# A change to a kernel

A Trainium2 kernel in Tile. Each change is traced through the code before it is run; then its result is given, and at the end why.

## The inputs

From the reference program:

~~~python
D_MODEL = 1024
BATCH = 1
SEQ = 512
DEPTH = 2
GRID_W = 64
CTX_LEN = 256
N_MIXERS = 3
EPS = 1e-6
POOL_WINDOWS = (2, 4, 8, 16)
POOL_GROUPS = 4
POOL_GW = D_MODEL // POOL_GROUPS
HEAD_DIM = 128
N_HEADS = D_MODEL // HEAD_DIM
N_KV_HEADS = N_HEADS // 2
QKV_WIDTH = (N_HEADS + 2 * N_KV_HEADS) * HEAD_DIM
ROPE_BASE = 10000.0
Q_BLOCK = 128
CHUNK = 128
GMLP_HALF = 2 * D_MODEL
GMLP_GROUPS = 8
GMLP_GW = GMLP_HALF // GMLP_GROUPS
D_FF = 4 * D_MODEL
kernel_name = "hybrid_pool_gqa_gmlp_dit_block"
_drawn_inputs = setup_inputs
def setup_inputs(seed: int = 0) -> dict:
    key = jax.random.key(seed)
    ks = jax.random.split(key, 24)
    f32 = jnp.float32
    D = D_MODEL
    nP, nA, nG = n_layers_of(0), n_layers_of(1), n_layers_of(2)
    def nrm(k, shape, s):
        return jax.random.normal(k, shape, f32) * s
    return {
        "x": nrm(ks[0], (BATCH, SEQ, D), 1.0),
        "c": nrm(ks[1], (BATCH, D), 1.0),
        "ctx": nrm(ks[2], (BATCH, CTX_LEN, D), 1.0),
        "c_ctx": nrm(ks[3], (D,), 1.0),
        "ada_w": nrm(ks[4], (DEPTH, D, 6 * D), 0.5 * D ** -0.5),
        "ada_b": nrm(ks[5], (DEPTH, 6 * D), 0.02),
        "norm_g": 1.0 + nrm(ks[6], (DEPTH, 2, D), 0.02),
        "mlp_w1": nrm(ks[7], (DEPTH, D, D_FF), D ** -0.5),
        "mlp_w2": nrm(ks[8], (DEPTH, D_FF, D), D_FF ** -0.5),
        "pool_w": nrm(ks[9], (nP, POOL_GROUPS, POOL_GW, POOL_GW), POOL_GW ** -0.5),
        "pool_scale": 1.0 + nrm(ks[10], (nP, D), 0.02),
        "attn_w_qkv": nrm(ks[11], (nA, D, QKV_WIDTH), D ** -0.5),
        "attn_w_o": nrm(ks[12], (nA, N_HEADS * HEAD_DIM, D), (N_HEADS * HEAD_DIM) ** -0.5),
        "attn_q_g": 1.0 + nrm(ks[13], (nA, HEAD_DIM), 0.02),
        "attn_k_g": 1.0 + nrm(ks[14], (nA, HEAD_DIM), 0.02),
        "gm_w_in": nrm(ks[15], (nG, D, 2 * GMLP_HALF), D ** -0.5),
        "gm_ln_g": 1.0 + nrm(ks[16], (nG, GMLP_HALF), 0.02),
        "gm_ln_b": nrm(ks[17], (nG, GMLP_HALF), 0.02),
        "gm_ws": nrm(ks[18], (nG, GMLP_GROUPS, CHUNK, CHUNK), CHUNK ** -0.5),
        "gm_bs": nrm(ks[19], (nG, GMLP_GROUPS, CHUNK), 0.02),
        "gm_w_out": nrm(ks[20], (nG, GMLP_HALF, D), GMLP_HALF ** -0.5),
        "final_g": 1.0 + nrm(ks[21], (D,), 0.02),
    }
def setup_inputs(seed=0):
    import zlib
    import numpy as np
    out = dict(_drawn_inputs(seed))
    spreads = {}
    factors = {'ctx': 5.938,
     'norm_g': 4.136,
     'pool_scale': 8.0,
     'attn_q_g': 26.809,
     'attn_k_g': 28.134,
     'final_g': 7.471}
    for name, (base, spread) in spreads.items():
        noise = np.random.default_rng([zlib.crc32(name.encode()), seed]).standard_normal(out[name].shape)
        drawn = base * np.exp(spread * noise) if base else spread * noise
        out[name] = __import__('jax').numpy.asarray(drawn.astype(out[name].dtype))
    for name, factor in factors.items():
        out[name] = (out[name] * factor).astype(out[name].dtype)
    return out
~~~

## The kernel

This version passes the check below. Parts that the changes do not touch are left out, as marked.

~~~python
import math
from contextlib import ExitStack
import concourse.bass as bass
import concourse.tile as tile
from concourse import mybir
from concourse._compat import with_exitstack
F32 = mybir.dt.float32
F32R = mybir.dt.float32r
AF = mybir.ActivationFunctionType
ALU = mybir.AluOpType
AX = mybir.AxisListType
P = 128
D = 1024
KT = D // P
SEQ = 512
CTX = 256
T = SEQ + CTX
FF = 4096
CH = 256
NCH = FF // CH
HD = 128
NH = 8
NKV = 4
EPS = 1e-6
WINDOWS = (2, 4, 8, 16)
PAD = 8
PADW = PAD + SEQ + PAD + CTX + PAD
LAT0 = PAD
CTX0 = PAD + SEQ + PAD
GRID_W = 64
PASSES = ((0, 0), (0, 1), (1, 0))
CG = 4
ADA_1 = (0, 2, 4, 5, 6, 1, 7, 3, 8, 9, 10, 11)
STRASSEN_FROM = (5, 4)
@with_exitstack
def dit_block_kernel(ctx: ExitStack, tc: tile.TileContext, xT, cols, adab, adaw, w1, w2, wqkv, wo,
                     poolw, gvec, rope, edge, eye, out):
    nc = tc.nc
    act, dve, pool, pe = nc.scalar, nc.vector, nc.gpsimd, nc.tensor
    def sb(stack, name, bufs):
        return stack.enter_context(tc.tile_pool(name=name, bufs=bufs))
    const = sb(ctx, "const", 1)
    big = sb(ctx, "big", 1)
    wp = sb(ctx, "wp", 4)
    ap_ = sb(ctx, "ap", 2)
    rp = sb(ctx, "rp", 2)
    sc = sb(ctx, "sc", 4)
    sm = sb(ctx, "sm", 4)
    mc = sb(ctx, "mc", 5)
    raws = sb(ctx, "raws", 2)
    mm, aux = (ctx.enter_context(tc.tile_pool(name=n, bufs=b, space=bass.MemoryType.PSUM))
               for n, b in (("mm", 2), ("aux", 4)))
    scope = ExitStack()
    praws = sb(scope, "praws", 7)
    pp = sb(scope, "pp", 1)
    accp, rbp = (sb(scope, "ss", 2), "ss"), (rp, "r")
    uid = [0]
    def new(p, shape, dt, tag, bufs=None):
        uid[0] += 1
        kw = {"bufs": bufs} if bufs else {}
        return p.tile(shape, dt, tag=tag, name=f"{tag}{uid[0]}", **kw)
    def ps_mm():
        return new(mm, [P, 1024], F32, "mm")
    def ps_aux():
        return new(aux, [P, 512], F32, "aux")
    def hilo(hi, lo, src, lo_eng=dve):
        act.activation(hi, src, AF.Copy)
        lo_eng.tensor_tensor(lo, src, hi.bitcast(F32), op=ALU.subtract)
    ident = const.tile([P, P], F32, tag="ident", name="ident")
    nc.sync.dma_start(ident, eye)
    pcol = const.tile([P, 8, KT], F32, tag="pcol", name="pcol")
    nc.sync.dma_start(pcol, cols)
    h_lat = big.tile([P, KT, SEQ], F32, tag="h_lat", name="h_lat")
    h_ctx = big.tile([P, KT, CTX], F32, tag="h_ctx", name="h_ctx")
    praw = (praws, [P, 1024], F32, "praw")
    ada_acc = ada_r = None
    early = []
    for k in range(0, KT, 2):
        nc.sync.dma_start(h_lat[:, k : k + 2], xT[:, k : k + 2, :SEQ])
        nc.sync.dma_start(h_ctx[:, k : k + 2], xT[:, k : k + 2, SEQ:])
        early.append(new(*praw))
        nc.sync.dma_start(early[-1], adaw[0, 2, k // 2])
    bcol = pp.tile([P, 2, 48], F32, tag="bcol", name="bcol")
    nc.sync.dma_start(bcol, adab)
    edges = pp.tile([P, 4, 2, PAD], F32, tag="edges", name="edges")
    nc.sync.dma_start(edges, edge)
    ones_r = const.tile([P, P], F32R, tag="ones", name="ones")
    one = new(sm, [P, P], F32, "dg", 2)
    dve.memset(one, 1.0)
    act.activation(ones_r, one, AF.Copy)
    ones = ones_r.bitcast(F32)
    neghalf = const.tile([P, 8], F32, tag="neghalf", name="neghalf")
    pool.memset(neghalf, -0.5)
    mod = [const.tile([P, 48, 2], F32, tag=f"mod{i}", name=f"mod{i}") for i in range(2)]
    dve.tensor_copy(mod[1], bcol[:, 1].unsqueeze(2).to_broadcast([P, 48, 2]))
    am = [[const.tile([P, KT, 2], F32, tag=f"am{i}{j}", name=f"am{i}{j}") for j in range(2)] for i in range(2)]
    gp = const.tile([P, KT, 2], F32, tag="gp", name="gp")
    s_f = const.tile([P, KT, 2], F32, tag="s_f", name="s_f")
    cc = pcol[:, 6:8, :].rearrange("p s k -> p k s")
    th = new(sm, [P, KT, 2], F32, "sm16", 2)
    act.activation(th, cc, AF.Tanh, scale=0.5)
    th2 = new(sm, [P, KT, 2], F32, "sm16", 2)
    dve.scalar_tensor_tensor(th2, th, 1.0, cc, op0=ALU.add, op1=ALU.mult)
    dve.tensor_scalar(s_f, th2, 0.5, None, op0=ALU.mult)
    s_w = new(pp, [P, KT, P // CG], F32, "s_w")
    dve.memset(s_w, 0.0)
    dve.tensor_copy(s_w[:, :, :2], s_f)
    def load_w(src, lo_eng=dve, ring=None, raw=None):
        t = new(wp, [P, 2, 1024], F32R, "w")
        if raw is None:
            raw = new(*(ring or (raws, [P, 1024], F32, "raw")))
            nc.sync.dma_start(raw, src)
        hilo(t[:, 0], t[:, 1], raw, lo_eng)
        return t
    def a_scale(i, j, k0, k1):
        ns = 1 if i and j else 2
        g = pcol[:, 2 * i + j, k0:k1].unsqueeze(2).to_broadcast([P, k1 - k0, ns])
        s = (1 + 3 * j) * 8
        dve.scalar_tensor_tensor(am[i][j][:, k0:k1, :ns], mod[i][:, s + k0 : s + k1, :ns], 1.0, g, op0=ALU.add, op1=ALU.mult)
    def ada_done(i, b):
        k0 = 4 * (b % 2)
        if b // 2 in (1, 4):
            a_scale(i, b // 2 // 3, k0, k0 + 4)
        if i == 0 and b // 2 == 2:
            g = pcol[:, 4, k0 : k0 + 4].unsqueeze(2).to_broadcast([P, 4, 2])
            dve.tensor_tensor(gp[:, k0 : k0 + 4], mod[0][:, 16 + k0 : 20 + k0], g, op=ALU.mult)
    def ada0_block(b):
        ps = ps_aux()
        for u in range(4):
            if early:
                t = early.pop(0)
            else:
                t = new(*praw)
                nc.sync.dma_start(t, adaw[0, b, u])
            for kk in range(2):
                kt = 2 * u + kk
                o = kt % CG * (P // CG)
                pe.matmul(ps[o : o + P // CG, :512], s_w[:, kt], t[:, kk * 512 : kk * 512 + 512],
                          start=kt < CG, stop=kt >= KT - CG)
        row = new(sc, [P, 512], F32, "sc")
        act.activation(row, ps[:, :512], AF.Copy)
        pt = ps_aux()
        for c in range(4):
            pe.transpose(pt[:, c * P : c * P + P], row[:, c * P : c * P + P], ident)
        tmp = new(sm, [P, 4, 2], F32, "sm8")
        sums = pt.rearrange("p (c j s) -> p c s j", c=4, j=CG)[:, :, :2]
        dve.tensor_reduce(tmp, sums, axis=AX.X, op=ALU.add)
        bias = bcol[:, 0, 4 * b : 4 * b + 4].unsqueeze(2).to_broadcast([P, 4, 2])
        dve.tensor_tensor(mod[0][:, 4 * b : 4 * b + 4], tmp, bias, op=ALU.add)
        ada_done(0, b)
    def ada1_block(b):
        streams = (0, 1) if b < 4 else (0,)
        acc = ada_acc
        for u in range(4):
            t = new(*praw)
            nc.sync.dma_start(t, adaw[1, b, u])
            for kk in range(2):
                w = t[:, kk * 512 : kk * 512 + 512]
                kt = 2 * u + kk
                for s in streams:
                    scal = s_f[:, kt, s : s + 1]
                    if kt == 0:
                        dve.tensor_scalar(acc[:, s], w, scal, None, op0=ALU.mult)
                    else:
                        dve.scalar_tensor_tensor(acc[:, s], w, scal, acc[:, s], op0=ALU.mult, op1=ALU.add)
        yield
        rows = []
        for s in streams:
            r = ada_r
            hilo(r[0], r[1], acc[:, s])
            ps = ps_aux()
            for x in range(2):
                pe.matmul(ps, ones_r, r[x], start=x == 0, stop=x == 1)
            row = new(sc, [1, 512], F32, "sc")
            act.activation(row, ps[:1], AF.Copy)
            rows.append(row)
        yield
        for s, row in zip(streams, rows):
            pt = ps_aux()
            for c in range(4):
                pe.transpose(pt[:, c : c + 1], row[:, c * P : c * P + P], ident[:1, :1])
            x = mod[1][:, 4 * b : 4 * b + 4, s]
            dve.tensor_tensor(x, pt[:, :4], x, op=ALU.add)
        ada_done(1, b)
    def hs(k0, k1, c0, n):
        if c0 < SEQ:
            return h_lat[:, k0:k1, c0 : c0 + n]
        return h_ctx[:, k0:k1, c0 - SEQ : c0 - SEQ + n]
    def new_m(name, ctx_too=True):
        parts = [[big.tile([P, KT, SEQ], F32R, tag=t, name=f"{name}_{t}") for t in ("m_hi", "m_lo")]]
        if ctx_too:
            parts.append([[mc.tile([P, 4, CTX], F32R, tag="mc", name=f"{name}_c{x}{i}") for i in range(2)] for x in range(2)])
        return parts
    def ms(m, x, k, c0, n):
        if c0 < SEQ:
            return m[0][x][:, k, c0 : c0 + n]
        k0, k = (k.start // 4, slice(k.start % 4, (k.stop - 1) % 4 + 1)) if isinstance(k, slice) else (k // 4, k % 4)
        return m[1][x][k0][:, k, c0 - SEQ : c0 - SEQ + n]
    def squares(acc, k, w, c0, n, place=None):
        if acc is None:
            acc = new(accp[0], [P, w, n], F32, accp[1]) if place is None else place
            act.activation(acc, hs(k, k + w, c0, n), AF.Square)
        else:
            sq = new(sc, [P, w, n], F32, "sc")
            act.activation(sq, hs(k, k + w, c0, n), AF.Square)
            dve.tensor_tensor(acc, acc, sq, op=ALU.add)
        return acc
    def all_squares(c0, n, place=None, k1=KT):
        acc, w = None, 512 // n if place is None else place.shape[1]
        for k in range(0, k1, w):
            acc = squares(acc, k, w, c0, n, place)
        return acc
    def spread_rstd(n, accs, bank=None):
        m = n // P
        ps, o = (ps_aux(), 256) if bank else (ps_mm(), 512)
        sums = [acc[:, j] for acc in accs for j in range(acc.shape[1])]
        for i in range(m):
            for j, x in enumerate(sums):
                pe.matmul(ps[:, i : i + 1], x[:, i * P : i * P + P], ones[:, :1], start=j == 0, stop=j == len(sums) - 1)
        var = new(sm, [P, m], F32, "sm8")
        dve.tensor_scalar(var, ps[:, :m], 1.0 / D, EPS, op0=ALU.mult, op1=ALU.add)
        rr = new(sm, [P, m], F32, "sm8")
        pool.tensor_tensor(rr, var, neghalf[:, :m], op=ALU.pow)
        for i in range(m):
            dg = new(sm, [P, P], F32, "dg", 2)
            dve.tensor_scalar(dg, ident, rr[:, i : i + 1], None, op0=ALU.mult)
            pe.matmul(ps[:, o + i * P : o + i * P + P], ones, dg, start=True, stop=True)
        return ps[:, o : o + n]
    def rstd(c0, n, acc=None, place=None, bank=None):
        ps = spread_rstd(n, [all_squares(c0, n) if acc is None else acc], bank)
        rb = new(rbp[0], [P, n], F32, rbp[1]) if place is None else place
        act.activation(rb, ps, AF.Copy)
        return rb
    def modulated(i, j, ranges, m, ctx_eng=dve):
        for k in range(0, KT, 2):
            for c0, n, rb in ranges:
                s = 0 if c0 < SEQ else 1
                w = 512 // n
                for k0 in range(k, k + 2, w):
                    t = new(sc, [P, w, n], F32, "sc")
                    (ctx_eng if s else dve).tensor_tensor(t, hs(k0, k0 + w, c0, n), rb.unsqueeze(1).to_broadcast([P, w, n]), op=ALU.mult)
                    for x in range(w):
                        a, b = am[i][j][:, k0 + x, s : s + 1], mod[i][:, 24 * j + k0 + x, s : s + 1]
                        if (k0 + x) % 2 == 0:
                            act.activation(t[:, x], t[:, x], AF.Identity, scale=a, bias=b)
                        else:
                            dve.tensor_scalar(t[:, x], t[:, x], a, b, op0=ALU.mult, op1=ALU.add)
                    hilo(ms(m, 0, slice(k0, k0 + w), c0, n), ms(m, 1, slice(k0, k0 + w), c0, n), t)
            yield
    def norm_steps(i, j, c0, n, m, acc=None, place=None, bank=None):
        rb = rstd(c0, n, acc, place, bank)
        yield
        yield from modulated(i, j, [(c0, n, rb)], m)
    def step(steps):
        while steps:
            try:
                next(steps[0])
                return
            except StopIteration:
                steps.pop(0)
    def run(*steps):
        steps = list(steps)
        while steps:
            step(steps)
    def add_gated(dt, ps, gate, c0, n):
        s = 0 if c0 < SEQ else 1
        h = hs(dt, dt + 1, c0, n)[:, 0]
        dve.scalar_tensor_tensor(h, ps, gate[:, dt, s : s + 1], h, op0=ALU.mult, op1=ALU.add)
    def blocks_of(ranges):
        for c0, n in ranges:
            while n > 0:
                k = min(n, 512 - c0 % 512)
                yield c0, k
                c0, n = c0 + k, n - k
    def m1_chunk(ws, outs, m, groups):
        n = max(c + n for rs in groups for c, n in rs)
        pss = []
        for _ in range(0, len(ws), 1024 // n):
            ps = ps_mm()
            pss.extend(ps[:, i * n : i * n + n] for i in range(1024 // n))
        for ranges in groups:
            for w, ps in zip(ws, pss):
                for k in range(KT):
                    for wx in range(2):
                        lhs = w[:, wx, k * P : k * P + P]
                        for ax in range(2 - wx):
                            for c0, cn in blocks_of(ranges):
                                pe.matmul(ps[:, c0 : c0 + cn], lhs, ms(m, ax, k, c0, cn),
                                          start=k + wx + ax == 0, stop=k == KT - 1 and wx == 1)
        for a, ps in zip(outs, pss):
            r = new(rp, [P, T], F32, "r")[:, :n]
            act.activation(r, ps, AF.Relu)
            hi = a[:, 0, :n]
            act.activation(hi, r, AF.Square)
            act.activation(r, r, AF.Square)
            dve.tensor_tensor(a[:, 1, :n], r, hi.bitcast(F32), op=ALU.subtract)
    def strassen_inputs(m, xs, tmp, cuts):
        def quarter(i, j):
            return [m[0][x][:, 4 * i : 4 * i + 4, 256 * j : 256 * j + 256] for x in range(2)]
        def total(dst, a, b, op):
            s, e = (new(tmp[0], [P, 4, 256], F32, tmp[1]) for _ in range(2))
            for o, x, eng in ((s, 0, dve), (e, 1, pool)):
                eng.tensor_tensor(o, a[x].bitcast(F32), b[x].bitcast(F32), op=op)
            dve.tensor_tensor(s, s, e, op=ALU.add)
            hilo(dst[0], dst[1], s)
        b11, b12, b21, b22 = (quarter(i, j) for i in range(2) for j in range(2))
        b7, b6, b1 = ([t[:, x] for x in range(2)] for t in xs)
        sums = ((b7, b21, b22, ALU.add), (b6, b11, b12, ALU.add), (b1, b11, b22, ALU.add),
                (b12, b12, b22, ALU.subtract), (b21, b21, b11, ALU.subtract))
        def steps(todo):
            for x in todo:
                total(*x)
                yield
        return (b22, b12, b21, b11, b7, b6, b1), [steps(sums[i:j]) for i, j in zip((0,) + cuts, cuts + (5,))]
    def m1_strassen(raw, inputs, a, op, m=None):
        op = op()
        a11, a12, a21, a22 = (raw[:, i, 512 * j : 512 * j + 512] for i in range(2) for j in range(2))
        ps, px, py = ps_mm(), ps_aux(), ps_aux()
        places = [ps[:, i * 256 : i * 256 + 256] for i in range(4)] + [px[:, :256], px[:, 256:], py[:, :256]]
        parts = [(a11, a12, ALU.add, -1), (a11, None, None, 1), (a22, None, None, 1), (a21, a22, ALU.add, -1),
                 (a12, a22, ALU.subtract, 1), (a21, a11, ALU.subtract, 1), (a11, a22, ALU.add, 1)]
        if m:
            parts += [(a12, None, None, 1), (a21, None, None, 1)]
        got = []
        for n, (x, y, how, sign) in enumerate(parts):
            w = op(n)
            got.append(w)
            if y is not None:
                t = new(sc, [P, 512], F32, "sc")
                pool.tensor_tensor(t, x, y, op=how)
                x = t
            if sign > 0:
                hilo(w[:, 0], w[:, 1], x, pool if n == 6 else dve)
            else:
                act.activation(w[:, 0], x, AF.Copy, scale=-1.0)
# ... lines 336 to 352 left out
        todo = [(c, c, 1, 5), (d, d, 0, 7)]
        if m:
            pc = ps_aux()
            for t, ws in enumerate(((got[1], got[7]), (got[8], got[2]))):
                for k in range(KT):
                    for wx in range(2):
                        for ax in range(2 - wx):
                            pe.matmul(pc[:, t * 256 : t * 256 + 256], ws[k // 4][:, wx, k % 4 * P : k % 4 * P + P],
                                      ms(m, ax, k, SEQ, CTX), start=k + wx + ax == 0, stop=k == KT - 1 and wx == 1)
            todo.append((new(sc, [P, 2, 256], F32, "sc"), pc.rearrange("p (q n) -> p q n", q=2), 2, 6))
        for r, src, o, stride in todo:
            hi, lo = (blocks[:, o + x : o + x + stride + 1 : stride] for x in (0, 3))
            act.activation(r, src, AF.Relu)
            act.activation(hi, r, AF.Square)
            act.activation(r, r, AF.Square)
            dve.tensor_tensor(lo, r, hi.bitcast(F32), op=ALU.subtract)
    beside = []
    def m2_chunk(ws, a, gate, ranges, side=None, start=(), at=6, each=None):
        blocks = list(blocks_of(ranges))
        for dt in range(KT):
            if dt in (4, 7):
                step(beside)
            if side is not None:
                if dt == at:
                    side.extend(start)
                step(side)
            if dt % 4 < 2:
                ps = ps_mm()
                places = [ps[:, c0 % SEQ + i * SEQ : c0 % SEQ + i * SEQ + n] for i, (c0, n) in enumerate(blocks)]
            else:
                places = [ps_aux()[:, :n] for _, n in blocks]
            for t in range(2):
                for wx in range(2):
                    lhs = ws[t][:, wx, dt * P : dt * P + P]
                    for ax in range(2 - wx):
                        for ps, (c0, n) in zip(places, blocks):
                            pe.matmul(ps, lhs, a[:, t, ax, c0 : c0 + n], start=t + wx + ax == 0,
                                      stop=t == 1 and wx == 1)
            for ps, (c0, n) in zip(places, blocks):
                add_gated(dt, ps, gate, c0, n)
            if each:
                each(dt)
    def mlp(i, m, total, last, first=None, between=None, ahead=None, strassen=None):
        gate = mod[i][:, 40:48]
        prev, acts, sides = None, [], []
        for c in range(NCH):
            w2s = ()
            if prev is not None and 5 <= c < NCH - 1:
                w2s = [load_w(w2[i, 2 * c - 2 + t]) for t in range(2)]
            if not acts:
                several = 2 if first and c == 0 else 1
                acts = [new(ap_, [P, 2, 2, T], F32R, "act") for _ in range(several)]
                if strassen and c > 1 and c >= strassen[0]:
                    raw = strassen[2]()
                    for t in range(2):
                        nc.sync.dma_start(raw[:, t], w1[i, 2 * c + t])
                    m1_strassen(raw, inputs, acts[0], strassen[3], m if total > SEQ else None)
                    ws = ()
                else:
                    ws = [load_w(w1[i, 2 * c + t]) for t in range(2 * several)]
                outs = [a[:, t] for a in acts for t in range(2)]
                if not ws:
                    pass
                elif several > 1:
                    m1_chunk(ws, outs, m, first)
                else:
                    for t in range(2):
                        m1_chunk(ws[t : t + 1], outs[t : t + 1], m, [[(0, total)]])
            a = acts.pop(0)
            if between:
                between(c)
            if c == NCH - 1:
                break
            if strassen and c == 1:
                strassen = strassen(m)
                inputs, sides = strassen[1]
            if prev is not None:
                side = [sides.pop(0)] if sides else []
                m2_chunk(w2s or [load_w(w2[i, 2 * c - 2 + t]) for t in range(2)], prev, gate, [(0, total)], side)
                run(*side)
            prev = a
        wa, wb = ([load_w(w2[i, 2 * c + t]) for t in range(2)] for c in (NCH - 2, NCH - 1))
        (rng, each, after), rest = last[0], last[1:]
        m2_chunk(wa, prev, gate, [rng])
        m2_chunk(wb, a, gate, [rng], each=each)
        side = []
        m2_chunk(wa, prev, gate, [(rest[0][0][0], sum(r[1] for r, _, _ in rest))], side, [after], 2)
        if ahead:
            ahead()
        after = ()
        for n, (rng, each, then) in enumerate(rest):
            m2_chunk(wb, a, gate, [rng], side, after, each=each)
            after = [then]
        run(*side)
        return after
    rbs = [rstd(0, SEQ), rstd(SEQ, CTX)]
    for b in (2, 3, 0, 1):
        ada0_block(b)
    rest = const.tile([P, KT, 2], F32, tag="rest", name="rest")
    for k in (0, 4):
        dve.tensor_tensor(rest[:, k : k + 4], mod[0][:, k : k + 4], mod[0][:, k : k + 4], op=ALU.subtract)
    pw = new(wp, [P, 2, 1024], F32, "w")
    nc.sync.dma_start(pw, poolw.rearrange("p (g n) -> p g n", g=2))
    for b in (4, 5):
        ada0_block(b)
    segs = ((0, 0, SEQ, LAT0), (1, SEQ, CTX, CTX0))
    accs = [None, None]
    for g in range(4):
        win = WINDOWS[g]
        if g < 2:
            buf = new(ap_, [P, 2, 2, PADW], F32, "act")
        else:
            buf = big.tile([P, 4096], F32, tag=("m_hi", "m_lo")[g - 2], name=f"pool{g}")
            buf = buf[:, : 4 * PADW].rearrange("p (i k n) -> p i k n", i=2, k=2)
        if g < 3:
            parts, engs = (slice(0, 2),), (dve,)
            ping = [new(pp, [P, 2, PADW], F32, "ping", 2) if g else buf[:, 1]]
        else:
            parts, engs = (slice(0, 1), slice(1, 2)), (dve, pool)
            ping = [new(mc, [P, 1, 1024], F32, "mc")[:, :, :PADW] for _ in range(2)]
        for z in (0, PAD + SEQ, PADW - PAD):
            pool.memset(buf[:, 0, :, z : z + PAD], 0.0)
        for kk in range(2):
            k = 2 * g + kk
            for s, c0, n, p0 in segs:
                dve.tensor_tensor(buf[:, 0, kk, p0 : p0 + n], hs(k, k + 1, c0, n)[:, 0], rbs[s], op=ALU.mult)
        places = [None] * 2
        for part, eng, pg in zip(parts, engs, ping):
            w = part.stop - part.start
            a = cur = buf[:, 0, part]
            free = [pg, buf[:, 1, part]]
            lo_, hi_ = 0, PADW
            for lv in range(g + 1):
                nxt = free[lv % 2]
                l, r = (1, 0) if lv == 0 else (2 ** (lv - 1), 2 ** (lv - 1))
                lo_, hi_ = lo_ + l, hi_ - r
                eng.tensor_tensor(nxt[:, :, lo_:hi_], cur[:, :, lo_ - l : hi_ - l], cur[:, :, lo_ + r : hi_ + r], op=ALU.add)
                cur = nxt
            for s, c0, n, p0 in segs:
                for e in range(2):
                    v = cur[:, :, p0 + e * (n - PAD) : p0 + e * (n - PAD) + PAD]
                    dve.tensor_tensor(v, v, edges[:, g, e].unsqueeze(1).to_broadcast([P, w, PAD]), op=ALU.mult)
            for s, c0, n, p0 in segs:
                v = cur[:, :, p0 : p0 + n]
                dve.scalar_tensor_tensor(v, v, 1.0 / win, a[:, :, p0 : p0 + n], op0=ALU.mult, op1=ALU.subtract)
                for kk in range(w):
                    k = 2 * g + part.start + kk
                    act.activation(v[:, kk], v[:, kk], AF.Identity, scale=am[0][0][:, k, s : s + 1], bias=rest[:, k, s : s + 1])
            for kk in range(w):
                places[part.start + kk] = cur[:, kk]
        for d in range(2):
            ps = ps_mm()
            for kc in range(2):
                o = (g % 2) * 512 + kc * 256 + d * P
                for s, c0, n, p0 in segs:
                    pe.matmul(ps[:, c0 : c0 + n], pw[:, g // 2, o : o + P], places[kc][:, p0 : p0 + n],
                              start=kc == 0, stop=kc == 1)
            for s, c0, n, p0 in segs:
                add_gated(2 * g + d, ps[:, c0 : c0 + n], gp, c0, n)
                accs[s] = squares(accs[s], 2 * g + d, 1, c0, n)
        if g in (1, 2):
            ada0_block((6, 8)[g - 1])
    rbs = [rstd(0, SEQ, accs[0]), rstd(SEQ, CTX, accs[1])]
    for b in (7, 9):
        ada0_block(b)
    m = new_m("m")
    run(modulated(0, 1, [(0, SEQ, rbs[0]), (SEQ, CTX, rbs[1])], m, pool))
    def between0(c):
        if c == 0:
            ada0_block(10)
            ada0_block(11)
        if 2 <= c < 14:
            beside.append(ada1_block(ADA_1[c - 2]))
            step(beside)
    parts = {}
    def lazy_m(name, ctx_too):
        if name not in parts:
            parts[name] = new_m(name, ctx_too)
        return parts[name]
    spot = {}
    def to_attn(c0, n):
        def place():
            if c0 not in spot:
                if c0 == SEQ:
                    spot[c0] = new(mc, [P, 2, 2, n], F32, "mc")
                else:
                    t = new(ap_, [P, 4, 2, n], F32, "act")
                    spot[0], spot[256] = t[:, :2], t[:, 2:]
            return spot[c0]
        def each(dt):
            if dt % 2:
                squares(place()[:, 0] if dt > 1 else None, dt - 1, 2, c0, n, place()[:, 0])
        def after():
            yield from norm_steps(1, 0, c0, n, lazy_m("a", True), place()[:, 0], place()[:, 1, 0])
        return (c0, n), each, after()
    last = [to_attn(SEQ, CTX), to_attn(0, 256), to_attn(256, 256)]
    kws = []
    def strassen0(m):
        nonlocal scope, praw, ada_acc, ada_r
        scope.close()
        scope = ExitStack()
        xsp, opp, rawp = sb(scope, "xs", 1), sb(scope, "op", 3), sb(scope, "pair", 1)
        xs = [xsp.tile([P, 2, 4, 256], F32R, tag=f"xs{i}", name=f"xs0{i}") for i in range(3)]
        praw = (raws, [P, 1024], F32, "raw")
        ada_acc = new(mc, [P, 2, 512], F32, "mc")
        ada_r = [xsp.tile([P, 512], F32R, tag=f"ada{x}", name=f"ada{x}") for x in range(2)]
        def op():
            got = {}
            def tile_of(n):
                for key, pair in (("a", (1, 2)), ("b", (7, 8))):
                    if n in pair:
                        if key not in got:
                            got[key] = new(wp, [P, 2, 2, 512], F32R, "w")
                        return got[key][:, n - pair[0]]
                return new(opp, [P, 2, 512], F32R, "op")
            return tile_of
        return STRASSEN_FROM[0], strassen_inputs(m, xs, (opp, "op"), (0, 1, 3)), lambda: new(rawp, [P, 2, 1024], F32, "pair"), op
    norm = mlp(0, m, T, last, between=between0, strassen=strassen0, ahead=lambda: kws.extend(load_w(wqkv[u], pool) for u in range(2)))
    am_ = lazy_m("a", True)
    scope.close()
    scope = ExitStack()
    kvp = sb(scope, "kvp", 1)
    accp = rbp = (mc, "mc")
    kk = kvp.tile([P, 2, NKV, T], F32R, tag="k", name="k")
    v = kvp.tile([P, 2, 6, NKV * HD], F32R, tag="v", name="v")
    tabs = big.tile([P, 4, 4, HD], F32, tag="h_ctx", name="tabs")
    scale = HD ** -0.5
    def project(ws, ps, width, tt):
        for k in range(KT):
            u, o = k * width // 1024, k * width % 1024
            for ax in range(2):
                lhs = ms(am_, ax, k, tt * P, P)
                for wx in range(2 - ax):
                    pe.matmul(ps, lhs, ws[u][:, wx, o : o + width], start=k + ax + wx == 0, stop=k == KT - 1 and ax == 1)
    def inv_rms(x, n):
        sq = new(sc, [P, n, HD], F32, "sc")
        act.activation(sq, x, AF.Square)
        ss = new(sm, [P, n], F32, "sm8")
        dve.tensor_reduce(ss, sq, axis=AX.X, op=ALU.add)
        dve.tensor_scalar(ss, ss, 1.0 / HD, EPS, op0=ALU.mult, op1=ALU.add)
        rr = new(sm, [P, n], F32, "rr", 4)
        pool.tensor_tensor(rr, ss, neghalf[:, :n], op=ALU.pow)
        return rr
    def rotated(ps, kind, t0, t, h):
        x = new(sc, [P, t, h, HD], F32, "sc")
        y = new(sc, [P, t, h, HD], F32, "sc")
        cos, sin = (tabs[:, 2 * kind + i, t0 : t0 + t] for i in range(2))
        p = ps.rearrange("p (t h c) -> p t h c", t=t, h=h)
        dve.tensor_tensor(x, p, cos.unsqueeze(2).to_broadcast([P, t, h, HD]), op=ALU.mult)
        for i, o in ((0, 64), (64, 0)):
            dve.tensor_tensor(y[:, :, :, i : i + 64], p[:, :, :, o : o + 64],
                              sin[:, :, i : i + 64].unsqueeze(2).to_broadcast([P, t, h, 64]), op=ALU.mult)
        dve.tensor_tensor(x, x, y, op=ALU.add)
        return x
    def k_tile(ws, tt):
        ps = ps_aux()
        project(ws, ps, NKV * HD, tt)
        yield
        ph = ps.rearrange("p (h c) -> p h c", h=NKV)
        rr = inv_rms(ph, NKV)
# ... lines 613 to 617 left out
        dve.tensor_tensor(x, x, rr.unsqueeze(2).to_broadcast([P, NKV, HD]), op=ALU.mult)
        yield
        pt = ps_aux()
# ... lines 621 to 624 left out
    def v_tile(ws, tt):
        ps = ps_aux()
        project(ws, ps, NKV * HD, tt)
        hilo(v[:, 0, tt], v[:, 1, tt], ps)
    def q_steps(ws, half, key):
        ps = ps_aux()
# ... lines 631 to 633 left out
        rr = inv_rms(ps.rearrange("p (n c) -> p n c", n=4), 4)
# ... lines 635 to 639 left out
        pt = ps_aux()
# ... lines 641 to 650 left out
        ps = ps_mm()
# ... lines 652 to 666 left out
    def turn(i, st):
        if i % 2 == 0:
            st["pT", i // 2] = new(ap_, [P, 2, 6, 256], F32R, "act")
        pT, pr, qq = st["pT", i // 2], st.pop(i), i % 2
        for b in range(2):
            pt = ps_aux()
            for k in range(3):
                o = (3 * b + k) * P
                pe.transpose(pt[:, k * P : k * P + P], pr[:, o : o + P], ident)
            hi, lo = (pT[:, x, 3 * b : 3 * b + 3, qq * P : qq * P + P] for x in range(2))
            hilo(hi, lo, pt[:, : 3 * P].rearrange("p (k q) -> p k q", k=3))
    def values(g, j, st):
        if j == 0:
            st["o"] = new(mc, [P, 2, 2, 256], F32R, "mc")
        o, pT = st["o"], st.pop(("pT", j))
        po = ps_aux()
        for px in range(2):
            for k in range(6):
                for vx in range(2 - px):
                    pe.matmul(po[:, :256], v[:, vx, k, g * HD : g * HD + HD], pT[:, px, k],
                              start=k + vx + px == 0, stop=k == 5 and px == 1)
        hilo(o[:, 0, j], o[:, 1, j], po[:, :256])
    def out_steps(half, o, ws, after):
        c0 = half * 256
# ... lines 691 to 703 left out
    def to_mlp(c0, n):
        return norm_steps(1, 1, c0, n, lazy_m("m2", False), bank=c0 > 0)
    TILES = (4, 5, 0, 1, 2, 3)
    ws = kws + [load_w(wqkv[u], (dve, pool)[u % 2]) for u in range(2, 4)]
# ... lines 708 to 711 left out
    gk = const.tile([P, HD], F32, tag="gk", name="gk")
# ... lines 713 to 715 left out
    def q_fill(g, ws):
        return [q_steps(ws, half, (g, half)) for half in range(2)]
# ... lines 718 to 724 left out
        for _ in range(1 + 2 * (n > 0)):
            step(norm)
    run(ks[4])
    prev = ks[5]
    fill = q_fill(0, [load_w(wqkv[8 + u], pool) for u in range(2)])
    ws = []
# ... lines 731 to 735 left out
        prev = fill[n]
# ... lines 737 to 763 left out
        def pair_done(g=g, half=half, i=i, ws=wos):
            values(g, i // 2, st)
            if i == 3:
                late.append(out_steps(half, st["o"], ws, to_mlp if g == NKV - 1 else None))
# ... lines 768 to 774 left out
    scope = ExitStack()
    accp, rbp = (sb(scope, "ss", 2), "ss"), (rp, "r")
    fin = sb(scope, "fin", 2)
    xsp = sb(scope, "xs", 1)
    def strassen1(m):
        def op():
            spare = new(big, [P, 2, 2, 512], F32R, "h_ctx")
            return lambda n: new(mc, [P, 2, 512], F32R, "mc") if n < 5 else spare[:, n - 5]
        xs = [xsp.tile([P, 2, 4, 256], F32R, tag=f"xs{i}", name=f"xs{i}") for i in range(3)]
        return STRASSEN_FROM[1], strassen_inputs(m, xs, (mc, "mc"), (1, 3)), lambda: new(fin, [P, 2, 1024], F32, "fin"), op
    def finish(c0, n):
        got = {}
        def each(dt):
            if dt == 0:
                got["t"] = new(fin, [P, KT, n], F32, "fin")
            got["acc"] = squares(got.get("acc"), dt, 1, c0, n)
        def after():
            rb, t, eng = spread_rstd(n, [got["acc"]]), got["t"], dve
            for k in range(KT):
                act.activation(t[:, k], hs(k, k + 1, c0, n)[:, 0], AF.Copy, scale=pcol[:, 5, k : k + 1])
            if c0 == 0:
                src, rb, eng = rb, new(rp, [P, n], F32, "r"), pool
                act.activation(rb, src, AF.Copy)
            for k in range(0, KT, 2):
                eng.tensor_tensor(t[:, k : k + 2], t[:, k : k + 2], rb.unsqueeze(1).to_broadcast([P, 2, n]), op=ALU.mult)
                nc.sync.dma_start(out[:, k : k + 2, c0 : c0 + n], t[:, k : k + 2])
                yield
# ... lines 802 to 804 left out
def _col(a):
    import numpy as np
    a = np.asarray(a)
    return np.moveaxis(a.reshape(a.shape[:-1] + (a.shape[-1] // P, P)), -1, 0)
def _halves(a):
    return a.reshape(a.shape[:-1] + (-1, 2, 2, 32)).swapaxes(-3, -2).reshape(a.shape)
# ... lines 811 to 817 left out
    adaw = np.asarray(inputs["ada_w"]).reshape(2, 4, 2, P, 12, 512).transpose(0, 4, 1, 3, 2, 5).reshape(2, 12, 4, P, 1024)
    w1 = np.asarray(inputs["mlp_w1"]).reshape(2, KT, P, FF // P, P).transpose(0, 3, 2, 1, 4).reshape(2, FF // P, P, D)
# ... lines 820 to 829 left out
    pw = np.asarray(inputs["pool_w"])[0].reshape(4, 2, P, 256).transpose(2, 0, 1, 3).reshape(P, 2048)
# ... lines 831 to 840 left out
    edge = np.ones((4, 2, PAD), f)
# ... lines 842 to 845 left out
    edge = np.broadcast_to(edge, (P, 4, 2, PAD))
    got = [xt, _col(cols), _col(inputs["ada_b"]), adaw, w1, w2, wg, wo, pw, gvec, rope, edge, np.eye(P, dtype=f)]
    return [np.ascontiguousarray(a, dtype=f) for a in got]
def kernel(**inputs):
# ... lines 850 to 854 left out
    for i, a in enumerate(arrays_of(inputs)):
        named[f"in_{i}_dram"] = a
        args.append(nc.dram_tensor(f"in_{i}_dram", a.shape, F32, kind="ExternalInput").ap())
    args.append(nc.dram_tensor("out_0_dram", (P, KT, SEQ), F32, kind="ExternalOutput").ap())
# ... lines 859 to 864 left out
~~~

## The check

Each version is built for the chip and then run in the instruction-level simulator with its race detector on. The run must end, and the outputs must be finite and agree with the reference within bounds. A version can fail by a data race, a semaphore race, a deadlock, NaN or inf, wrong values, a read of memory that it has not written, or a refusal by the build. The simulator fills memory that was never written with NaN and refuses most reads of bytes that still belong to an earlier tile. Tile gives a tile its slot at its first write; tiles of one tag take their slots in the order in which the code first writes them, while other ready work may be reordered; a deadlock over slots is found when the kernel is built. The race detector takes semaphore waits and drains, with what follows from them, as order. Queue order serves between TensorE's matmuls and transposes, except in the row-tile case below; on another engine it does not order a compute instruction's write after an earlier compute instruction's read, whatever the distance. It also counts as data races, when nothing orders them, two engines on one PSUM bank and 32-partition quadrant, reads included; two matmuls from different row tiles of one tiling mode into one bank and quadrant; and two Pool instructions in which different Q7 cores both read or both write the same 16 partitions, the cores being counted from each operand's start partition. A wait on an engine's compute instruction covers its earlier compute instructions. Most reads of SBUF or PSUM bytes last written under another tensor's name are refused, padding included.

## Change 1, to the kernel above

~~~diff
--- before.py
+++ after.py
@@ -53,7 +53,7 @@
     scope = ExitStack()
     praws = sb(scope, "praws", 7)
     pp = sb(scope, "pp", 1)
-    accp, rbp = (sb(scope, "ss", 2), "ss"), (rp, "r")
+    accp, rbp = (mc, "mc"), (rp, "r")
     uid = [0]
     def new(p, shape, dt, tag, bufs=None):
         uid[0] += 1
@@ -74,16 +74,18 @@
     h_ctx = big.tile([P, KT, CTX], F32, tag="h_ctx", name="h_ctx")
     praw = (praws, [P, 1024], F32, "praw")
     ada_acc = ada_r = None
-    early = []
+    edges = pp.tile([P, 4, 2, PAD], F32, tag="edges", name="edges")
+    nc.sync.dma_start(edges, edge)
     for k in range(0, KT, 2):
         nc.sync.dma_start(h_lat[:, k : k + 2], xT[:, k : k + 2, :SEQ])
         nc.sync.dma_start(h_ctx[:, k : k + 2], xT[:, k : k + 2, SEQ:])
-        early.append(new(*praw))
-        nc.sync.dma_start(early[-1], adaw[0, 2, k // 2])
     bcol = pp.tile([P, 2, 48], F32, tag="bcol", name="bcol")
     nc.sync.dma_start(bcol, adab)
-    edges = pp.tile([P, 4, 2, PAD], F32, tag="edges", name="edges")
-    nc.sync.dma_start(edges, edge)
+    early = [new(*praw) for _ in range(4)]
+    for u in range(4):
+        nc.sync.dma_start(early[u], adaw[0, 2, u])
+    pw = pp.tile([P, KT, 256], F32, tag="pw", name="pw")
+    nc.sync.dma_start(pw, poolw.rearrange("p (k n) -> p k n", k=KT))
     ones_r = const.tile([P, P], F32R, tag="ones", name="ones")
     one = new(sm, [P, P], F32, "dg", 2)
     dve.memset(one, 1.0)
@@ -210,9 +212,8 @@
         for k in range(0, k1, w):
             acc = squares(acc, k, w, c0, n, place)
         return acc
-    def spread_rstd(n, accs, bank=None):
+    def rstd_cols(n, accs, ps):
         m = n // P
-        ps, o = (ps_aux(), 256) if bank else (ps_mm(), 512)
         sums = [acc[:, j] for acc in accs for j in range(acc.shape[1])]
         for i in range(m):
             for j, x in enumerate(sums):
@@ -221,7 +222,11 @@
         dve.tensor_scalar(var, ps[:, :m], 1.0 / D, EPS, op0=ALU.mult, op1=ALU.add)
         rr = new(sm, [P, m], F32, "sm8")
         pool.tensor_tensor(rr, var, neghalf[:, :m], op=ALU.pow)
-        for i in range(m):
+        return rr
+    def spread_rstd(n, accs, bank=None):
+        ps, o = (ps_aux(), 256) if bank else (ps_mm(), 512)
+        rr = rstd_cols(n, accs, ps)
+        for i in range(n // P):
             dg = new(sm, [P, P], F32, "dg", 2)
             dve.tensor_scalar(dg, ident, rr[:, i : i + 1], None, op0=ALU.mult)
             pe.matmul(ps[:, o + i * P : o + i * P + P], ones, dg, start=True, stop=True)
@@ -287,7 +292,10 @@
                             for c0, cn in blocks_of(ranges):
                                 pe.matmul(ps[:, c0 : c0 + cn], lhs, ms(m, ax, k, c0, cn),
                                           start=k + wx + ax == 0, stop=k == KT - 1 and wx == 1)
+        m1_done(outs, pss)
+    def m1_done(outs, pss):
         for a, ps in zip(outs, pss):
+            n = ps.shape[1]
             r = new(rp, [P, T], F32, "r")[:, :n]
             act.activation(r, ps, AF.Relu)
             hi = a[:, 0, :n]
@@ -392,9 +400,9 @@
                 add_gated(dt, ps, gate, c0, n)
             if each:
                 each(dt)
-    def mlp(i, m, total, last, first=None, between=None, ahead=None, strassen=None):
+    def mlp(i, m, total, last, first=None, between=None, ahead=None, strassen=None, acts=()):
         gate = mod[i][:, 40:48]
-        prev, acts, sides = None, [], []
+        prev, acts, sides = None, list(acts), []
         for c in range(NCH):
             w2s = ()
             if prev is not None and 5 <= c < NCH - 1:
@@ -445,82 +453,135 @@
             after = [then]
         run(*side)
         return after
-    rbs = [rstd(0, SEQ), rstd(SEQ, CTX)]
-    for b in (2, 3, 0, 1):
-        ada0_block(b)
-    rest = const.tile([P, KT, 2], F32, tag="rest", name="rest")
-    for k in (0, 4):
-        dve.tensor_tensor(rest[:, k : k + 4], mod[0][:, k : k + 4], mod[0][:, k : k + 4], op=ALU.subtract)
-    pw = new(wp, [P, 2, 1024], F32, "w")
-    nc.sync.dma_start(pw, poolw.rearrange("p (g n) -> p g n", g=2))
-    for b in (4, 5):
-        ada0_block(b)
-    segs = ((0, 0, SEQ, LAT0), (1, SEQ, CTX, CTX0))
+    bands = pp.tile([P, 4, 3, P + 2 * PAD], F32, tag="bands", name="bands")
+    steps = [pp.tile([P, P + 4 * PAD], F32, tag=f"step{i}", name=f"step{i}") for i in range(3)]
+    for z in (0, P + 2 * PAD):
+        pool.memset(steps[0][:, z : z + 2 * PAD], 0.0)
+    dve.tensor_copy(steps[0][:, 2 * PAD : 2 * PAD + P], ident)
+    cur, lo_, hi_ = steps[0], 0, P + 4 * PAD
+    for g, win in enumerate(WINDOWS):
+        nxt = steps[1 + g % 2]
+        l, r = (1, 0) if g == 0 else (2 ** (g - 1), 2 ** (g - 1))
+        lo_, hi_ = lo_ + l, hi_ - r
+        dve.tensor_tensor(nxt[:, lo_:hi_], cur[:, lo_ - l : hi_ - l], cur[:, lo_ + r : hi_ + r], op=ALU.add)
+        cur = nxt
+        for e in range(3):
+            todo = [(bands[:, g, e, 1:], cur[:, PAD + 1 : 3 * PAD + P], PAD + 1)]
+            if e:
+                o = PAD if e == 1 else P
+                v = new(sm, [P, PAD], F32, "sm8")
+                dve.tensor_tensor(v, cur[:, PAD + o : 2 * PAD + o], edges[:, g, e - 1], op=ALU.mult)
+                todo.append((bands[:, g, e, o : o + PAD], v, PAD + o))
+            for dst, src, o in todo:
+                dve.scalar_tensor_tensor(dst, src, 1.0 / win, steps[0][:, o : o + dst.shape[1]], op0=ALU.mult, op1=ALU.subtract)
+    segs = ((0, 0, SEQ), (1, SEQ, CTX))
+    turned = [big.tile([P, 4, D], F32, tag=t, name=f"turned_{t}")[:, i] for t, n in (("m_hi", 4), ("m_lo", 2)) for i in range(n)]
+    for s, c0, n in segs:
+        rr = rstd_cols(n, [all_squares(c0, n)], ps_aux())
+        for i in range(n // P):
+            ps = ps_mm()
+            for k in range(KT):
+                pe.transpose(ps[:, k * P : k * P + P], hs(k, k + 1, c0 + i * P, P)[:, 0], ident)
+            act.activation(turned[c0 // P + i], ps, AF.Copy, scale=rr[:, i : i + 1])
+    pooled = [new(ap_, [P, 2, 2, T], F32, "act").rearrange("p a b n -> p (a b) n") for _ in range(2)]
+    def pool_tile(k):
+        g, ps = k // 2, ps_mm()
+        w = WINDOWS[g] // 2
+        for s, c0, n in segs:
+            for i in range(n // P):
+                e = 1 if i == 0 else 2 if i == n // P - 1 else 0
+                a = PAD if e == 1 else PAD + 1 - w
+                b = PAD + P if e == 2 else PAD + P + w
+                o = c0 + i * P - PAD
+                pe.matmul(ps[:, o + a : o + b], turned[c0 // P + i][:, k * P : k * P + P], bands[:, g, e, a:b],
+                          start=i == 0, stop=i == n // P - 1, skip_group_check=True)
+        dst = pooled[k // 4][:, k % 4]
+        if k % 2:
+            act.activation(dst, ps[:, :T], AF.Copy)
+        else:
+            dve.tensor_copy(dst, ps[:, :T])
+    aw = [new(wp, [P, KT, 256], F32, "w") for _ in range(2)]
+    def scaled_weights(k0, k1):
+        for k in range(k0, k1):
+            act.activation(aw[0][:, k], pw[:, k], AF.Copy, scale=am[0][0][:, k, 0:1])
+            dve.tensor_scalar(aw[1][:, k], pw[:, k], am[0][0][:, k, 1:2], None, op0=ALU.mult)
     accs = [None, None]
-    for g in range(4):
-        win = WINDOWS[g]
-        if g < 2:
-            buf = new(ap_, [P, 2, 2, PADW], F32, "act")
-        else:
-            buf = big.tile([P, 4096], F32, tag=("m_hi", "m_lo")[g - 2], name=f"pool{g}")
-            buf = buf[:, : 4 * PADW].rearrange("p (i k n) -> p i k n", i=2, k=2)
-        if g < 3:
-            parts, engs = (slice(0, 2),), (dve,)
-            ping = [new(pp, [P, 2, PADW], F32, "ping", 2) if g else buf[:, 1]]
-        else:
-            parts, engs = (slice(0, 1), slice(1, 2)), (dve, pool)
-            ping = [new(mc, [P, 1, 1024], F32, "mc")[:, :, :PADW] for _ in range(2)]
-        for z in (0, PAD + SEQ, PADW - PAD):
-            pool.memset(buf[:, 0, :, z : z + PAD], 0.0)
-        for kk in range(2):
-            k = 2 * g + kk
-            for s, c0, n, p0 in segs:
-                dve.tensor_tensor(buf[:, 0, kk, p0 : p0 + n], hs(k, k + 1, c0, n)[:, 0], rbs[s], op=ALU.mult)
-        places = [None] * 2
-        for part, eng, pg in zip(parts, engs, ping):
-            w = part.stop - part.start
-            a = cur = buf[:, 0, part]
-            free = [pg, buf[:, 1, part]]
-            lo_, hi_ = 0, PADW
-            for lv in range(g + 1):
-                nxt = free[lv % 2]
-                l, r = (1, 0) if lv == 0 else (2 ** (lv - 1), 2 ** (lv - 1))
-                lo_, hi_ = lo_ + l, hi_ - r
-                eng.tensor_tensor(nxt[:, :, lo_:hi_], cur[:, :, lo_ - l : hi_ - l], cur[:, :, lo_ + r : hi_ + r], op=ALU.add)
-                cur = nxt
-            for s, c0, n, p0 in segs:
-                for e in range(2):
-                    v = cur[:, :, p0 + e * (n - PAD) : p0 + e * (n - PAD) + PAD]
-                    dve.tensor_tensor(v, v, edges[:, g, e].unsqueeze(1).to_broadcast([P, w, PAD]), op=ALU.mult)
-            for s, c0, n, p0 in segs:
-                v = cur[:, :, p0 : p0 + n]
-                dve.scalar_tensor_tensor(v, v, 1.0 / win, a[:, :, p0 : p0 + n], op0=ALU.mult, op1=ALU.subtract)
-                for kk in range(w):
-                    k = 2 * g + part.start + kk
-                    act.activation(v[:, kk], v[:, kk], AF.Identity, scale=am[0][0][:, k, s : s + 1], bias=rest[:, k, s : s + 1])
-            for kk in range(w):
-                places[part.start + kk] = cur[:, kk]
+    def mix_group(g):
         for d in range(2):
             ps = ps_mm()
-            for kc in range(2):
-                o = (g % 2) * 512 + kc * 256 + d * P
-                for s, c0, n, p0 in segs:
-                    pe.matmul(ps[:, c0 : c0 + n], pw[:, g // 2, o : o + P], places[kc][:, p0 : p0 + n],
+            for s, c0, n in segs:
+                for kc in range(2):
+                    k = 2 * g + kc
+                    pe.matmul(ps[:, c0 : c0 + n], aw[s][:, k, d * P : d * P + P], pooled[k // 4][:, k % 4, c0 : c0 + n],
                               start=kc == 0, stop=kc == 1)
-            for s, c0, n, p0 in segs:
                 add_gated(2 * g + d, ps[:, c0 : c0 + n], gp, c0, n)
                 accs[s] = squares(accs[s], 2 * g + d, 1, c0, n)
-        if g in (1, 2):
-            ada0_block((6, 8)[g - 1])
+    for k in range(4):
+        pool_tile(k)
+    ada0_block(2)
+    scaled_weights(0, 4)
+    for k in range(4, 8):
+        pool_tile(k)
+    ada0_block(4)
+    mix_group(0)
+    ada0_block(3)
+    scaled_weights(4, 8)
+    mix_group(1)
+    ada0_block(5)
+    mix_group(2)
+    ada0_block(6)
+    mix_group(3)
+    ada0_block(8)
     rbs = [rstd(0, SEQ, accs[0]), rstd(SEQ, CTX, accs[1])]
-    for b in (7, 9):
-        ada0_block(b)
     m = new_m("m")
-    run(modulated(0, 1, [(0, SEQ, rbs[0]), (SEQ, CTX, rbs[1])], m, pool))
+    making = modulated(0, 1, [(0, SEQ, rbs[0]), (SEQ, CTX, rbs[1])], m, pool)
+    ws = [load_w(w1[0, t]) for t in range(2)]
+    act0 = new(ap_, [P, 2, 2, T], F32R, "act")
+    pss = [ps_mm()[:, :T] for _ in range(2)]
+    for k0 in range(0, KT, 4):
+        if k0:
+            ada0_block(7)
+            ada0_block(9)
+        for k in range(k0, k0 + 4):
+            if k % 2 == 0:
+                next(making)
+            for w, ps in zip(ws, pss):
+                for wx in range(2):
+                    lhs = w[:, wx, k * P : k * P + P]
+                    for ax in range(2 - wx):
+                        for _, c0, n in segs:
+                            pe.matmul(ps[:, c0 : c0 + n], lhs, ms(m, ax, k, c0, n),
+                                      start=k + wx + ax == 0, stop=k == KT - 1 and wx == 1)
+    run(making)
+    m1_done([act0[:, t] for t in range(2)], pss)
+    def rest_of_shift():
+        rest = s_w[:, :, :2]
+        dve.tensor_tensor(rest, mod[0][:, :KT], mod[0][:, :KT], op=ALU.subtract)
+        ps = ps_aux()
+        for kc in range(2):
+            for g in range(4):
+                o = g * (P // CG)
+                pe.matmul(ps[o : o + P // CG, :256], s_w[:, 2 * g + kc], pw[:, 2 * g + kc], start=kc == 0, stop=kc == 1)
+        row = new(sc, [P, 256], F32, "sc")
+        act.activation(row, ps[:, :256], AF.Copy)
+        pt = ps_aux()
+        for d in range(2):
+            pe.transpose(pt[:, d * P : d * P + P], row[:, d * P : d * P + P], ident)
+        left = new(sm, [P, 4, 2, 2], F32, "sm16", 2)
+        dve.tensor_tensor(left, pt[:, :256].rearrange("p (d g s) -> p g d s", d=2, g=4)[:, :, :, :2],
+                          gp.rearrange("p (g d) s -> p g d s", d=2), op=ALU.mult)
+        for k in range(KT):
+            for s, c0, n in segs:
+                h = hs(k, k + 1, c0, n)[:, 0]
+                act.activation(h, h, AF.Identity, bias=left[:, k // 2, k % 2, s : s + 1])
     def between0(c):
         if c == 0:
             ada0_block(10)
             ada0_block(11)
+            ada0_block(0)
+        if c == 1:
+            ada0_block(1)
+            rest_of_shift()
         if 2 <= c < 14:
             beside.append(ada1_block(ADA_1[c - 2]))
             step(beside)
@@ -567,7 +628,7 @@
                 return new(opp, [P, 2, 512], F32R, "op")
             return tile_of
         return STRASSEN_FROM[0], strassen_inputs(m, xs, (opp, "op"), (0, 1, 3)), lambda: new(rawp, [P, 2, 1024], F32, "pair"), op
-    norm = mlp(0, m, T, last, between=between0, strassen=strassen0, ahead=lambda: kws.extend(load_w(wqkv[u], pool) for u in range(2)))
+    norm = mlp(0, m, T, last, between=between0, strassen=strassen0, acts=[act0], ahead=lambda: kws.extend(load_w(wqkv[u], pool) for u in range(2)))
     am_ = lazy_m("a", True)
     scope.close()
     scope = ExitStack()
~~~

### Trace

**Step 1. Hunks in order.**
- `accp` moves from the scoped `ss` pool to `(mc, "mc")`.
- The `edges` load moves up, the four `early` loads move after `bcol`, and `pw` becomes a `pp` tile of [P, 8, 256].
- `rstd_cols` is split out of `spread_rstd`; its PSUM tile is now passed in.
- `m1_done` is split out of `m1_chunk`, with `n` taken from `ps.shape[1]`.
- `mlp` gains `acts`.
- The pooling block is replaced. `bands` and `steps` go in `pp`; `turned` takes tags `m_hi` and `m_lo` of `big`; `pooled` takes tag `act`; `aw` takes tag `w`. `pool_tile`, `scaled_weights` and `mix_group` are new, and the first MLP chunk is interleaved with `modulated`.
- `rest_of_shift` is added, and `between0` also runs ada blocks 0 and 1.
- The `mlp(0, ...)` call passes `acts=[act0]`.

**Step 2. `accp` on `mc`.** The tag has 5 slots of 4096 bytes ([P, 4, 256] F32). Its tiles in order are two `all_squares` sums, `accs[0]`, `accs[1]`, and then four context tiles of `m`. The sums are finished by the matmuls in `rstd_cols`, before later tiles need them. `ada_acc` then takes the fifth slot beside the four `m` tiles, as before. This holds.

**Step 3. Scope space.** `praws` is 7 × 4096 = 28672. `pp` holds bcol 384, edges 256, s_w 1024, pw 8192, bands 4·3·144·4 = 6912 and steps 3·640 = 1920, which is 18688. The sum is 47360. The next scope has xs 24576, op 12288, pair 8192 and ada 4096, which is 49152. The first scope stays below the one that already fits. Tag `act` shrinks from 12672 to 12288, and `aw` is 8192 like any `w` tile.

**Step 4. Early loads.** The first `ada0_block` called is `ada0_block(2)`, and `early` holds `adaw[0, 2, u]`. The data match the block.

**Step 5. Band matrices.** The valid range after the four levels is lo_ = 1+1+2+4 = 8 and hi_ = 160−7 = 153. The source `cur[:, PAD + 1 : 3 * PAD + P]` is 9..152, which lies inside. The destination `bands[..., 1:]` is 143 wide, as is the source. The edge patch for e=2 has o=128, source 136..143, inside too. Row p of a window is nonzero for tokens p−w+1..p+w. With e=0 `pool_tile` takes a = 9−w and b = 136+w, which are exactly those columns; for w=8 that is 1..143, and column 0 is never read.

**Step 6. PSUM accumulation in `pool_tile`.** For latent tiles, i=0 writes 0..128+w−1 with start, and i=1 starts at 129−w. Does a column touched for the first time by a later matmul accumulate onto old data? The Trainium skill's PSUM page says that the first flag clears the bits of the whole 2 KiB bank, and a later matmul overwrites where the bit is clear and adds where it is set. Context columns 512..767 lie in the second bank, with their own start. The arithmetic is sound.

**Step 7. Storage of `turned`.** The line is
`turned = [big.tile([P, 4, D], F32, tag=t, name=f"turned_{t}")[:, i] for t, n in (("m_hi", 4), ("m_lo", 2)) for i in range(n)]`.
How many tiles does it make? The element expression, with its `big.tile(...)` call, is evaluated on each inner trip. Trips: (m_hi, 0), (m_hi, 1), (m_hi, 2), (m_hi, 3), (m_lo, 0), (m_lo, 1). That is six calls and six tiles, each with one quarter used, rather than one tile per tag with several views.

`big = sb(ctx, "big", 1)` gives each tag one slot. Four separate tiles therefore contend for the single `m_hi` slot and two for `m_lo`. A slot is granted at the first write and returned when all accessors of its tile have finished.

**Step 8. Does the slot come free?** For s=0, i=0 the line `act.activation(turned[c0 // P + i], ps, AF.Copy, scale=rr[:, i : i + 1])` writes `turned[0]`, which takes the `m_hi` slot. For i=1, `turned[1]` is a different tile of the same tag, so its write must wait for the release of `turned[0]`.

The readers of `turned[0]` are the i=0 matmuls of `pool_tile(k)` for k = 0..7. Could reordering bring them all forward? Each `pool_tile` takes `ps_mm()`, and `mm` has 2 slots. The slot of `pool_tile(0)` returns only after `dve.tensor_copy(dst, ps[:, :T])`, which reads columns 0..767 and so depends on the matmuls from `turned[1]` through `turned[5]`. Even if both slots were given to `pool_tile(0)` and `pool_tile(1)`, the i=0 matmul of `pool_tile(2)` would have no slot.

So `turned[1]` waits for `turned[0]`; `turned[0]` waits for the i=0 matmul of `pool_tile(7)`; that waits for the earlier `ps_mm` slots; those wait for `turned[1]`. The cycle holds in every order. The same tag order also places the transposes of tiles 1 to 5 in `ps_mm` ahead of `pool_tile(0)`: the bank holding the transposes for `turned[1]` cannot be drained either.

**Step 9. Repeated names.** Four tiles receive the name `turned_m_hi`. No printed line shows that a repeated name is refused, so this supports no separate finding.

**Step 10. Mixing and ada order.** Block 2 makes `am[0][0][:, 0:4]` before `scaled_weights(0, 4)`, and block 3 does the same for 4..8. Block 4 makes `gp` 0..3 before groups 0 and 1; block 5 precedes group 2. In the interleaved chunk, blocks 6 and 8 serve k < 4, while 7 and 9 run before the third `next(making)`. All scalars are written before use.

**Step 11. Interleaved chunk slots.** The two `pss` tiles hold both `mm` slots. Blocks 7 and 9 use only `ps_aux`, and `modulated` uses no PSUM. The two `aw` and two `w1` tiles fill the four `w` slots. `act0` is written in `m1_done`, after `pooled` has been read. No second cycle appears.

**Step 12. `rest_of_shift`.** Blocks 0 and 1 run before it, so `mod[0][:, :KT]` is written. The difference is zero, like the removed `rest`, and adds nothing to h. `s_w` has no later ada0 user, and `scope.close()` follows `between(1)`. This holds.

**Step 13. Forecast.** The one fault found is the `turned` comprehension: four live tiles in a one-slot tag, with their release dependent on one another's writes. It is certain on every schedule and is met while slots are assigned, before simulation. The build should report a deadlock over the `m_hi` slot. A refusal over the repeated name is only a lesser possibility.

Verdict before the run: it deadlocks (chance of passing: 4 in 100).

### Result

The version deadlocked.

~~~text
DeadlockException: Deadlock detected!
Tile turned_m_hi_193 (needed by I-249, InstActivation from kernel.py::485) is waiting for a slot of tag 'm_hi' of pool 'big' (bufs=1); all of that tag's slots are held by turned_m_hi_192.
Tile mm31_260 (needed by I-261, InstMatmult from kernel.py::484) is waiting for a slot of tag 'mm' of pool 'mm' (bufs=2); all of that tag's slots are held by mm29_240, mm30_250.
Tile praw103_587 (needed by I-588, InstDMACopy from kernel.py::136) is waiting for a slot of tag 'praw' of pool 'praws' (bufs=7); all of that tag's slots are held by praw100_575, praw101_579, praw102_583, praw86_521, praw87_525, praw88_529, praw89_533.
Tile raw219_1215 (needed by I-1216, InstDMACopy from kernel.py::114) is waiting for a slot of tag 'raw' of pool 'raws' (bufs=2); all of that tag's slots are held by raw198_1020, raw200_1025.
Tile w197_1019 (needed by I-1022, InstActivation from kernel.py::67) is waiting for a slot of tag 'w' of pool 'wp' (bufs=4); all of that tag's slots are held by w135_699, w137_704, w43_312, w44_313.
If the tiles on a line above must be live at the same time, raise bufs= for their tag or give some of them another tag.
  line 920, in kernel: with tile.TileContext(nc) as tc:
~~~

## Trying a fix

Steps 7 and 8 found this. `turned_m_hi_193`, wanted by I-249, is the second `big.tile` call of the comprehension, and `turned_m_hi_192` holds the sole `m_hi` slot (bufs=1). `mm29_240` and `mm30_250` are undrained transposes; the remaining lines are work queued behind them.

~~~diff
--- before.py
+++ after.py
@@ -476,5 +476,6 @@
                 dve.scalar_tensor_tensor(dst, src, 1.0 / win, steps[0][:, o : o + dst.shape[1]], op0=ALU.mult, op1=ALU.subtract)
     segs = ((0, 0, SEQ), (1, SEQ, CTX))
-    turned = [big.tile([P, 4, D], F32, tag=t, name=f"turned_{t}")[:, i] for t, n in (("m_hi", 4), ("m_lo", 2)) for i in range(n)]
+    stores = [big.tile([P, 4, D], F32, tag=t, name=f"turned_{t}") for t in ("m_hi", "m_lo")]
+    turned = [stores[i // 4][:, i % 4] for i in range(6)]
     for s, c0, n in segs:
         rr = rstd_cols(n, [all_squares(c0, n)], ps_aux())
~~~

Two tiles now exist, one per tag: four views lie in `m_hi` and two in `m_lo`, so no activation waits for a second slot and each `mm` tile drains. Each tile takes 16384 bytes, as `m` does, and is released after `pool_tile(7)`, before `modulated` writes `m`. No second cycle appears over the other tags. What remains is a fault past scheduling, in the band edges or the partial PSUM accumulation; recounting those found none. Chance of passing: 85 in 100.

The patched version passed the check.

The run confirms that one tile per tag removes the deadlock and that the rest of change 1 passes with it; the patched version was not run on a chip. It cures the fault and gives up nothing of the change. `pooled` and `aw` also build tiles in comprehensions, two each within `bufs` of 2 and 4, so neither needs mending. No run tested the other hunks one by one, so the pass speaks for them only together.

## Why change 1 failed

Tile gives a slot at a tile's first write and takes it back after the last use, so tiles that must be live together may not outnumber the `bufs` of their tag. The rule comes from the check's text, `bufs=1` on `big` and the message. Before the change each of these tags got a single pooling tile: the loop over `g` called `big.tile` once for `m_hi` (g=2) and once for `m_lo` (g=3).

On a chip. The build stops while the instructions are being ordered, so no program exists and nothing reaches a chip.

The trace in hindsight. Steps 7 and 8 decided it, and their cause is the real one. Step 8 speaks of one bank for the transposes of `turned[1]`; they fill a [P, 1024] F32 tile, which is 4096 bytes per partition and so two banks. The wait is for that tile's slot, and the argument stands.

Step 2 holds: `ada_acc` is the ninth tile of tag `mc`, and it takes the one of the five slots that the four context tiles of `m` leave.

Step 9's doubt is settled by the message: tiles given the same name got distinct suffixes, and the build went on to slot assignment. The patched version repeats no name among these tiles.

To carry over. When a list comprehension builds views of a Tile tile, count how often the `tile()` call itself runs, and compare the tiles live together with the `bufs` of their tag.
